# Two-layer trunk: attention, bidirectional state-space scan, gated convolution, gated feed-forward

A Trainium2 kernel in raw Bass, and a series of changes to it. Each change is traced through the code, then its result is given.

The kernel runs two layers over a resident stream `X`, and each layer walks the list `CHUNKS` of weight chunks. The sync engine loads chunks into the two halves of `W`, the scalar engine writes the rounded part `WHI`, a subtraction writes the remainder `WLO`, and the tensor engine forms the tiles in PSUM, with three products per block. Inside the `SLOTS` loop the 16 scan heads go through row sums in banks 2 and 3, decay matrices in three rotating `head_e` buffers, and `within`, `from_states` and `combine`. `TILE_BANK` gives every tile of `TILES` a PSUM bank and the number of earlier tiles in it, and `evac` counts the tiles that have been drained. All order between engines comes from semaphores, where `at(k)` means the layer number times the per-layer count, plus `k`.

## The inputs

The reference program's inputs, by name, type and shape:

~~~text
x: float32 [1, 512, 1024]
rel_table: float32 [32, 8]
norm1_g: float32 [2, 1024]
w_in: float32 [2, 1024, 5664]
q_norm_g: float32 [2, 64]
k_norm_g: float32 [2, 64]
ssd_conv_w: float32 [2, 7, 1536]
ssd_conv_b: float32 [2, 1536]
ssd_dt_bias: float32 [2, 2, 16]
ssd_a_log: float32 [2, 2, 16]
ssd_d: float32 [2, 16]
ssd_norm_g: float32 [2, 1024]
sc_conv_w: float32 [2, 3, 512]
sc_conv_b: float32 [2, 512]
w_out: float32 [2, 2048, 1024]
norm2_g: float32 [2, 1024]
ffn_w_up: float32 [2, 1024, 5632]
ffn_conv_w: float32 [2, 3, 5632]
ffn_conv_b: float32 [2, 5632]
ffn_w_down: float32 [2, 2816, 1024]
~~~

## The kernel

This version passes the check below. Parts that the changes do not touch are left out, as marked.

~~~python
import math
from contextlib import ExitStack
import numpy as np
import concourse.bass as bass
from concourse import mybir
F32, F32R = mybir.dt.float32, mybir.dt.float32r
ACT, ALU = mybir.ActivationFunctionType, mybir.AluOpType
P = 128
D_MODEL, SEQ, DEPTH = 1024, 512, 2
HEADS, HEAD_DIM = 8, 64
PATTERNS = ((128, 1), (512, 4), (2048, 16))
BUCKETS, MAX_DISTANCE = 32, 1024
SSD_HEADS, SSD_GROUPS = 16, 2
SSD_TAPS, D_FF = 7, 2816
EPS, NEG = 1e-6, -1e30
ATTN_W, SSD_W, SC_W = 512, 1024, 512
KT = D_MODEL // P
QT = SEQ // P
CHUNK = KT * P
FF_T = D_FF // P
DOWN_C = -(-FF_T // KT)
DIR = 32
REL = 2 * SEQ
TOEP = 2 * SEQ - P
COPIES = P // 8 + 7
C_XBC, C_QK, C_V, C_Z, C_SC = 0, 12, 20, 24, 32
C_DT = 44
_at = 0
def _cols(n):
    global _at
    _at += n
    return _at - n
PA_N1, PA_N2, PA_QG, PA_KG = _cols(KT), _cols(KT), _cols(1), _cols(1)
PA_CONV7, PA_D, PA_SNG = _cols(12 * 8), _cols(8), _cols(8)
PA_SC, PA_FF = _cols(4 * 4), _cols(2 * FF_T * 4)
PA_DTB, PA_ALOG = _cols(64), _cols(64)
PA_N = _at
CONSTS = ("ident", "ones", "le", "ge", "gt", "lt", "headones")
OUT_ORDER = [(m, j) for j in range(2) for m in range(6)] + [(m, j) for m in (6, 7) for j in range(2)]
XBC_ORDER = (8, 9, 10, 11, 0, 1, 2, 3, 4, 5, 6, 7)
CHUNKS = ([("qk", n) for n in range(8)] + [("dt", 0)] + [("v", j) for j in range(4)] + [("xbc", n) for n in XBC_ORDER]
          + [("sc", j) for j in range(12)] + [("z", t) for t in range(8)] + [("o1", m) for m in range(8)]
          + [("o2", m) for m in range(8)] + [("up", j) for j in range(2 * FF_T)] + [("dn", i) for i in range(DOWN_C * KT)])
NCH = len(CHUNKS)
POS = {c: i for i, c in enumerate(CHUNKS)}
SLOTS = CHUNKS[POS["sc", 0]:POS["o2", 0]]
TILES = ([("qk", n) for n in range(8)] + [("dt", 0)] + [("xbc", n) for n in XBC_ORDER] + [("sc", j) for j in range(12)]
         + [("z", t) for t in range(8)] + [("o1", m) for m in range(8)] + [("o2", h) for h in range(16)] + [("up", j) for j in range(2 * FF_T)] + [("down", m) for m in range(KT)])
def _tile_banks():
    place, used, last = {}, {0: 0, 1: 0, 7: 0}, 1
    for kind, i in TILES:
        if kind in ("xbc", "o2", "up"):
            last = (1, 7, 0)[(XBC_ORDER.index(i) if kind == "xbc" else i) % 3]
        else:
            last = 1 - last % 7
        place[kind, i] = last, used[last]
        used[last] += 1
    return place, used
TILE_BANK, BANK_USES = _tile_banks()
XBC_BANK7 = sum(TILE_BANK["xbc", n][0] == 7 for n in XBC_ORDER)
UNITS = 4 * HEADS
PAIRS = UNITS // 2
BLOCKS_BEFORE = [11 * (p + 1) // 2 for p in range(PAIRS)]
LAST_PAIR = {n: min(p for p in range(PAIRS) if BLOCKS_BEFORE[p] >= KT * n) for n in range(1, 12)}
def head_of(u):
    return 2 * (u // 8) + u % 2, u % 8 // 2
GROUP_AT = (2, 14)
ROWS_AT = {GROUP_AT[h // 8] + 3 + h % 8: h for h in range(SSD_HEADS)}
PAIR_AT = {GROUP_AT[t // 4] + 5 + 2 * (t % 4): t for t in range(SSD_HEADS // 2)}
NORMS = ("norm1", "ssd0", "ssd1", "norm2")
class Count:
    def __init__(self, handle, per, now):
        self.handle, self.per, self.now = handle, per, now
    def at(self, k):
        return self.handle, self.now[0] * self.per + k
class Steps:
    def __init__(self, eng, sem):
        self.eng, self.sem, self.n = eng, sem, 0
    def __call__(self, ins):
        ins.then_inc(self.sem, 1)
        self.n += 1
        self.eng.wait_ge(self.sem, self.n)
def build_trunk(nc, a):
    ctx = ExitStack()
    now = [0]
    def sb(name, shape, dt=F32):
        return ctx.enter_context(nc.sbuf_tensor(f"sb_{name}", shape, dt))
    def region(name, kb, *parts):
        found = {}
        for n, at, shape, dt in parts:
            assert at * 1024 + 4 * math.prod(shape[1:]) <= kb * 1024, n
            with ExitStack() as st:
                if at:
                    st.enter_context(nc.sbuf_tensor(f"pad_{n}", [P, int(at * 256)], F32))
                found[n] = st.enter_context(nc.sbuf_tensor(f"sb_{n}", shape, dt))
        sb(name, [P, int(kb * 256)])
        return found
    def sem(name, per=0):
        return Count(ctx.enter_context(nc.semaphore(name)), per, now)
    X = sb("x_stream", [P, KT, SEQ])
    CON = sb("constants", [P, len(CONSTS), P])
    con = {n: CON[:, i, :] for i, n in enumerate(CONSTS)}
    SEL = sb("selectors", [P, 64], F32R)
    PAR = sb("params", [P, DEPTH, PA_N])
    EPSC = sb("eps_columns", [P, 2])
    W = sb("w_raw", [P, 2, CHUNK])
    WHI = sb("w_hi", [P, 2, CHUNK], F32R)
    WLO = sb("w_lo", [P, 2, CHUNK], F32R)
    T = sb("t_normed", [P, 2, SEQ])
    SQ = sb("squares", [P, 2, SEQ])
    RS = sb("rstd", [P, 2, SEQ])
    RSTD, RSTD2 = RS[:, 0, :], RS[:, 1, :]
    RCOL = sb("rstd_columns", [P, QT])
    DT = sb("dt", [P, QT, 64])
    DA = sb("dt_a", [P, QT, 64])
    SM = sb("small", [P, 4, QT * 64])
    EW = sb("decays", [P, QT, P])
    WS = sb("state_weights", [P, QT, 64])
    AS = SM[:, 0, :].rearrange("p (c n) -> p c n", n=64)
    NEGMAX = sb("neg_max", [P, 4])
    DEN = sb("softmax_sums", [P, 4])
    RDEN = sb("softmax_recips", [P, 4])
# ... lines 123 to 126 left out
    HHI, HLO, SQS = rh["h_hi"], rh["h_lo"], rh["sq_ssd"]
# ... lines 128 to 147 left out
    Q, K, XC, BC, V, QKSQ = (rm[n] for n in ("q_raw", "k_raw", "xc", "bc", "v", "qk_sq"))
    PTS, S, PR, BIAS = (rm[n] for n in ("probs_t", "scores", "probs", "bias_t"))
    QHI, QLO, KHI, KLO = (rm[n] for n in ("q_high", "q_low", "k_high", "k_low"))
    XT, SIN, BT, CS, EA, CB, E = (rm[n] for n in ("x_tok", "s_in", "b_tok", "cs", "exp_cs", "cb", "e"))
    HEAD_E = (E[:, 0, :, :], E[:, 1, :, :], SQ[:, :, :])
    SCC, CX, SCA, SCP, Z = (rm[n] for n in ("sc_c", "sc_cx", "sc_acc", "sc_prod", "z"))
    FHI, FLO, FG, FV, FS, FP = (rm[n] for n in ("ff_hi", "ff_lo", "ff_gate", "ff_val", "ff_silu", "ff_prod"))
    def mixed(part, k):
        if k < 8:
            return rm[f"m{part}_{('at', 'sc')[k // 4]}"][:, k % 4, :]
        return (rh[f"m{part}_ssd0"] if k < 12 else rm[f"m{part}_ssd1"])[:, k % 4, :]
    def conv_tile(n):
        return XC[:, n, :] if n < 8 else BC[:, n - 8, :]
    BANK = ctx.enter_context(nc.psum_tensor("banks", [P, 8, SEQ], F32))
    def bank(i):
        return BANK[:, i, :]
    scratch = nc.dram_tensor("bias_rows", [HEADS, COPIES, REL], F32).ap()
# ... lines 165 to 191 left out
    dt_tr, dt_x, dt_e, dt_w, dt_ln, a_exp, dt_done, lndt_done, da_done = (
        sem(n, 1) for n in ("dt_tr", "dt_x", "dt_e", "dt_w", "dt_ln", "a_exp", "dt_done", "lndt_done", "da_done"))
    cs_mm, cs_row, cs_hi, cs_lo, cs_tr, cs_col, dec_mm, dec_exp, ws_done = (
        sem(n, 1) for n in ("cs_mm", "cs_row", "cs_hi_done", "cs_lo_done", "cs_tr", "cs_col", "dec_mm", "dec_exp", "ws_done"))
    tok_tr, tok_copied = sem("tok_tr", 10), sem("tok_copied", 10)
    cb_mm, cb_done, xs_done, st_mm, sin_done = sem("cb_mm", 2), sem("cb_done", 4), sem("xs_done", 12), sem("st_mm", 12), sem("sin_done", 12)
    ab_mm, seg_read, seg_done, e_done, ea_done, g_done, gs_done, y_mm = (
        sem(n, SSD_HEADS) for n in ("ab_mm", "seg_read", "seg_done", "e_done", "ea_done", "g_done", "gs_done", "y_mm"))
    yo_mm, y_read, t_read, z_copied, y_comb = (sem(n, 8) for n in ("yo_mm", "y_read", "t_read", "z_copied", "y_comb"))
    z_done = sem("z_done", 2)
    ff_tap, ff_silu, ff_hi, ff_lo = sem("ff_tap", 2 * FF_T), sem("ff_silu_done", FF_T), sem("ff_hi_done", FF_T), sem("ff_lo_done", FF_T)
    def head_e(h):
        return HEAD_E[h % 8 % 3]
    def par(col, n=1):
        return PAR[:, now[0], col:col + n]
    def column(d, h):
        return d * DIR + h
    def direction_chunk(j):
        d, i = j % 2, j // 2
        return d, (i if d == 0 else QT - 1 - i)
    block = ctx.enter_context(nc.Block())
    @block.sync
    def _(sp):
        x_rows = a["x_t"].rearrange("(k p) s -> p k s", p=P)
        par_rows = a["params"].rearrange("l p n -> p l n")
        def load_x(i):
            sp.dma_start(X[:, 2 * i:2 * i + 2, :], x_rows[:, 2 * i:2 * i + 2, :]).then_inc(x_landed[i].handle, 16)
        sp.dma_start(PAR[:, :, 0:PA_CONV7], par_rows[:, :, 0:PA_CONV7]).then_inc(gains_landed.handle, 16)
        load_x(0)
        def bias(h):
            rows = bass.AP(scratch.tensor, h * COPIES * REL + P - 1, [[REL - 8, P // 8], [REL - 1, 8], [1, TOEP]])
            sp.dma_start(BIAS[:, h % 4, :], rows)\
                .then_inc(bias_landed[h % 4].handle, 16)
        def load(pos, src, row, n=CHUNK):
            g = now[0] * NCH + pos
            if g >= 2:
                sp.wait_ge(w_lo.handle, g - 1)
            sp.dma_start(W[:, g % 2, 0:n], src[row, :, 0:n]).then_inc(w_landed[g % 2].handle, 16)
        for layer in range(DEPTH):
            now[0] = layer
            for pos, (kind, i) in enumerate(CHUNKS):
                if kind == "dt":
                    g = layer * NCH + pos
                    sp.wait_ge(w_lo.handle, g - 1)
                    sp.dma_start(W[:, g % 2, 0:512].rearrange("p (a n) -> p a n", a=2),
                                 a["w_dt"][2 * layer:2 * layer + 2, :, :].rearrange("a p n -> p a n"))\
# ... lines 238 to 268 left out
        for m in range(KT):
            b, k = TILE_BANK["down", m]
            sp.wait_ge(*evac[b].at(k + 1))
            sp.dma_start(out_rows[:, m, :], X[:, m, :]).then_inc(x_stored.handle, 16)
        sp.wait_ge(x_stored.handle, 16 * KT)
    @block.gpsimd
    def _(pool):
        g = nc.gpsimd
        def w_low(n):
            pool.wait_ge(w_hi.handle, n + 1)
            g.tensor_tensor(WLO[:, n % 2, :], W[:, n % 2, :], WHI[:, n % 2, :].bitcast(F32), ALU.subtract).then_inc(w_lo.handle, 1)
        def low_after(kind, i):
            n = now[0] * NCH + POS[kind, i] + 2
            if n < DEPTH * NCH:
                w_low(n)
        def sum_squares(grp):
            pool.wait_ge(*y_sq.at(4 * grp + 4))
            g.tensor_tensor(SQS[:, 0:2, :], SQS[:, 0:2, :], SQS[:, 2:4, :], ALU.add).then_inc(y_tree.handle, 1)
            pool.wait_ge(*y_tree.at(2 * grp + 1))
            g.tensor_tensor(SQS[:, 0, :], SQS[:, 0, :], SQS[:, 1, :], ALU.add).then_inc(y_tree.handle, 1)
        def scale_states(n):
            grp, j = n // 6, n % 6
            d, c = direction_chunk(j)
            col = column(d, 8 * grp)
            pool.wait_ge(*ws_done.at(1))
            pool.wait_ge(*tok_copied.at(5 * grp + 5))
            if j >= 2:
                pool.wait_ge(*st_mm.at(n - 1))
            g.tensor_tensor(SQ[:, j % 2, :].rearrange("p (h e) -> p h e", e=64), XT[:, c, :].rearrange("p (h e) -> p h e", e=64),
                            WS[:, c, col:col + 8].unsqueeze(2).to_broadcast([P, 8, 64]), ALU.mult).then_inc(xs_done.handle, 1)
        def add_directions(h):
            pool.wait_ge(*g_done.at(h + 1))
            g.tensor_tensor(head_e(h)[:, 0, :], head_e(h)[:, 0, :], head_e(h)[:, 1, :], ALU.add).then_inc(gs_done.handle, 1)
        def add_backward(t):
            pool.wait_ge(*y_read.at(t + 1))
            g.tensor_tensor(XC[:, t, 0:SEQ - P], XC[:, t, 0:SEQ - P], T[:, 1, 0:SEQ - P], ALU.add).then_inc(t_read.handle, 1)
        def gate(t):
            pool.wait_ge(*t_read.at(t + 1))
            pool.wait_ge(*z_done.at(t // 4 + 1))
            g.tensor_tensor(XC[:, t, :], XC[:, t, :], Z[:, t % 4, :], ALU.mult).then_inc(y_comb.handle, 1)
        w_low(0)
        w_low(1)
        for layer in range(DEPTH):
            now[0] = layer
            for pos in range(POS["sc", 0]):
                low_after(*CHUNKS[pos])
                if layer == 0 and CHUNKS[pos] == ("qk", 2):
                    pool.wait_ge(bias_row.handle, 2)
                    g.dma_start(scratch[:, :, :], rm["bias_row"][:, :].unsqueeze(1).to_broadcast([HEADS, COPIES, REL]))\
                        .then_inc(bias_stored.handle, 16)
            for s, (kind, i) in enumerate(SLOTS):
                low_after(kind, i)
                if kind == "sc" and i % 3 == 2:
                    t = i // 3
                    pool.wait_ge(*sc_hi.at(t + 1))
                    g.tensor_tensor(rm["ml_sc"][:, t, :], SCP[:, :], rm["mh_sc"][:, t, :].bitcast(F32), ALU.subtract)\
                        .then_inc(sc_lo.handle, 1)
                for grp in range(SSD_GROUPS):
                    if 0 <= s - GROUP_AT[grp] < 3:
                        for j in range(2):
                            scale_states(6 * grp + 2 * (s - GROUP_AT[grp]) + j)
                if s in ROWS_AT:
                    add_directions(ROWS_AT[s])
                if s in PAIR_AT:
                    add_backward(PAIR_AT[s])
                if s in (16, 17):
                    gate(2 * (s - 16))
                    gate(2 * (s - 16) + 1)
# ... lines 337 to 345 left out
            for j in range(2 * FF_T):
                low_after("up", j)
                if j % 2 == 1:
                    t = j // 2
                    pool.wait_ge(*ff_hi.at(t + 1))
                    g.tensor_tensor(FLO[:, t, :], FP[:, :], FHI[:, t, :].bitcast(F32), ALU.subtract).then_inc(ff_lo.handle, 1)
            for i in range(DOWN_C * KT):
                low_after("dn", i)
    @block.scalar
    def _(act):
        sc = nc.scalar
        def w_high(n):
            act.wait_ge(w_landed[n % 2].handle, 16 * (n // 2 + 1))
            sc.activation(WHI[:, n % 2, :], W[:, n % 2, :], ACT.Copy).then_inc(w_hi.handle, 1)
        def high_after(kind, i):
            act.wait_ge(*w_used.at(POS[kind, i] + 1))
            n = now[0] * NCH + POS[kind, i] + 2
            if n < DEPTH * NCH:
                w_high(n)
        def norm_high(norm, k):
            sc.activation(HHI[:, k, :], X[:, k, :], ACT.Copy, scale=par((PA_N1, PA_N2)[norm] + k)).then_inc(n_hi.handle, 1)
        def norm_square(norm, k):
            if k >= 2:
                act.wait_ge(*sq_added.at(7 * norm + k - 1))
            sc.activation(SQ[:, min(k, 1), :], X[:, k, :], ACT.Square).then_inc(sq_done.handle, 1)
        def first_square(k):
            sc.activation(QKSQ[:, k, :], X[:, k, :], ACT.Square).then_inc(sq_done.handle, 1)
        def root(name, src, mean_scale):
            n = NORMS.index(name)
            act.wait_ge(*ss_done.at(n + 1))
            dst = (RSTD, RSTD2, rm["rstd_ssd1"][:, :], RSTD)[n]
            sc.activation(dst, src, ACT.Ln, bias=EPSC[:, 0:1], scale=mean_scale).then_inc(ln_done.handle, 1)
            act.wait_ge(*ln_done.at(n + 1))
            sc.activation(dst, dst, ACT.Exp, scale=-0.5).then_inc(root_done.handle, 1)
        def scan_square(t):
            act.wait_ge(*y_comb.at(t + 1))
            if t >= 4:
                act.wait_ge(*ss_done.at(NORMS.index("ssd0") + 1))
            sc.activation(SQS[:, t % 4, :], XC[:, t, :], ACT.Square).then_inc(y_sq.handle, 1)
        def scan_high(t):
            act.wait_ge(*y_comb.at(t + 1))
            sc.activation(mixed("h", 8 + t), XC[:, t, :], ACT.Copy, scale=par(PA_SNG + t)).then_inc(y_hi.handle, 1)
        def qk_root_of(n):
            act.wait_ge(*qk_ss.at(n + 1))
            sc.activation(QKSQ[:, n, :], bank(6 + n % 2), ACT.Ln, bias=EPSC[:, 1 - n // 4:2 - n // 4],
                          scale=1.0 if n < 4 else 1.0 / HEAD_DIM).then_inc(qk_ln.handle, 1)
            act.wait_ge(*qk_ln.at(n + 1))
            sc.activation(QKSQ[:, n, :], QKSQ[:, n, :], ACT.Exp, scale=-0.5).then_inc(qk_root.handle, 1)
        def split_high(n):
            act.wait_ge(*qk_norm.at(n + 1))
            sc.activation((QHI, KHI)[n // 4][:, n % 4, :], (Q, K)[n // 4][:, n % 4, :], ACT.Copy).then_inc(qk_high.handle, 1)
        def centre_tap(i):
            n = XBC_ORDER[i]
            b, _ = TILE_BANK["xbc", n]
            col = PA_CONV7 + 8 * n
            act.wait_ge(*xbc_scaled.at(i + 1))
            sc.activation(conv_tile(n), bank(b), ACT.Identity, bias=par(col + 7), scale=par(col + 3)).then_inc(tap_first.handle, 1)
        def at_soft(u):
            act.wait_ge(*at_neg.at(u + 1))
            if u >= 4:
                act.wait_ge(*at_tr.at(u - 3))
            sc.activation(PR[:, u % 4, :], S[:, u % 2, :], ACT.Exp, bias=NEGMAX[:, u % 4:u % 4 + 1], scale=-1.0,
                          accum_out=DEN[:, u % 4:u % 4 + 1]).then_inc(at_exp.handle, 1)
        def at_evac(u):
            act.wait_ge(*at_tr.at(u + 1))
            if u >= 4:
                act.wait_ge(*at_pv.at(u - u % 2 - 2))
            sc.activation(PTS[:, u % 4, :, :], bank(4 + u % 2).rearrange("p (j i) -> p j i", i=P), ACT.Copy).then_inc(at_ptc.handle, 1)
        def at_out(t):
            act.wait_ge(*at_pv.at(8 * t + 8))
            sc.activation(rm["mh_at"][:, t, :], bank(6), ACT.Copy).then_inc(at_hi.handle, 1)
        act.wait_ge(eps_done.handle, 2)
        for layer in range(DEPTH):
# ... lines 419 to 432 left out
            for n in range(8):
                b, k = TILE_BANK["qk", n]
                high_after("qk", n)
                act.wait_ge(*evac[b].at(k + 1))
                sc.activation(QKSQ[:, n, :], (Q, K)[n // 4][:, n % 4, :], ACT.Square).then_inc(qk_sq.handle, 1)
                if n >= 1:
# ... lines 439 to 449 left out
            act.wait_ge(par_landed.handle, 16)
            sc.activation(SM[:, 1, :], SM[:, 1, :], ACT.Exp).then_inc(dt_e.handle, 1)
            sc.activation(par(PA_ALOG, 64), par(PA_ALOG, 64), ACT.Exp).then_inc(a_exp.handle, 1)
            sc.activation(RCOL[:, :], bank(6).rearrange("p (c n) -> p c n", n=P)[:, :, 64], ACT.Copy).then_inc(r_col.handle, 1)
            act.wait_ge(*dt_w.at(1))
# ... lines 455 to 479 left out
                if p and p % 4 == 0:
                    at_out(p // 4 - 1)
            centre_tap(11)
            at_evac(UNITS - 2)
            at_evac(UNITS - 1)
            for s, (kind, i) in enumerate(SLOTS):
                high_after(kind, i)
                if s == 0:
                    at_out(3)
                    act.wait_ge(*cs_mm.at(1))
                    sc.activation(T[0:64, 0, :], BANK[0:64, 2, :], ACT.Copy).then_inc(cs_row.handle, 1)
                    sc.activation(CS[0:64, :], BANK[0:64, 2, :], ACT.Copy).then_inc(cs_hi.handle, 1)
                    act.wait_ge(*dec_mm.at(1))
                    sc.activation(EW[:, :, :], bank(4).rearrange("p (c n) -> p c n", n=P), ACT.Exp).then_inc(dec_exp.handle, 1)
                    for b in (0, 1, 7):
                        last = max(k for (kd, _), (bk, k) in TILE_BANK.items() if kd == "xbc" and bk == b)
                        act.wait_ge(*evac[b].at(last + 1))
                    for part in (BC[:, :, :], XC[:, 0:4, :], XC[:, 4:8, :]):
                        sc.activation(part, part, ACT.Silu).then_inc(silu_done.handle, 1)
                    sc.preload_act_table_set("natural_log_exp_and_others")
                if s in GROUP_AT:
                    grp = GROUP_AT.index(s)
                    for n in range(5):
                        act.wait_ge(*tok_tr.at(5 * grp + n + 1))
                        dst = BT[:, :, :].rearrange("p c n -> p (c n)") if n == 0 else XT[:, n - 1, :]
                        sc.activation(dst, bank((2, 4, 5, 6, 7)[n]), ACT.Copy).then_inc(tok_copied.handle, 1)
                if s in ROWS_AT:
                    h = ROWS_AT[s]
                    half = slice(64 * (h % 2), 64 * (h % 2) + 64)
                    act.wait_ge(*seg_read.at(h + 1))
                    if h >= 4:
                        act.wait_ge(*y_read.at(h // 2 - 1))
                    sc.activation(EA[half, (h // 2) % 2, :, :].rearrange("p d l -> p (d l)"),
                                  BANK[half, 2:4, :].rearrange("p b s -> p (b s)")[:, P:P + 768], ACT.Exp).then_inc(ea_done.handle, 1)
                    act.wait_ge(*seg_done.at(h + 1))
                    sc.activation(head_e(h), head_e(h), ACT.Exp).then_inc(e_done.handle, 1)
                if kind == "sc" and i % 3 == 1:
                    t = i // 3
                    b, n = TILE_BANK[kind, i]
                    act.wait_ge(*evac[b].at(n + 1))
                    if t:
                        act.wait_ge(*sc_hi.at(t))
                    sc.activation(SCA[:, :], CX[:, :], ACT.Identity, bias=par(PA_SC + 4 * t + 3), scale=par(PA_SC + 4 * t + 1))\
                        .then_inc(cx_tap.handle, 1)
                if kind == "z" and i % 4 == 3:
                    for last in (i - 1, i):
                        b, n = TILE_BANK[kind, last]
                        act.wait_ge(*evac[b].at(n + 1))
                    sc.activation(Z[:, :, :], Z[:, :, :], ACT.Silu).then_inc(z_done.handle, 1)
                    sc.preload_act_table_set("natural_log_exp_and_others")
                if 20 <= s < 24:
                    scan_square(s - 20)
                    scan_high(s - 20)
                if s == 26:
                    root("ssd0", bank(6), 1.0 * SSD_GROUPS / SSD_W)
                    for t in range(4, 7):
                        scan_square(t)
            scan_square(7)
            act.wait_ge(*y_read.at(8))
            for t in range(4, 8):
                scan_high(t)
            for m in range(KT):
                if m == KT - 1:
                    act.wait_ge(*o2_first.at(KT))
                    act.wait_ge(*x_added.at(KT - 1))
                    for k in range(4, KT - 1):
                        norm_high(1, k)
# ... lines 547 to 558 left out
            for j in range(2 * FF_T):
# ... lines 560 to 569 left out
                if j % 2 == 1:
                    b, n = TILE_BANK["up", j - 1]
                    act.wait_ge(*evac[b].at(n + 1))
                    if t:
                        act.wait_ge(*ff_hi.at(t))
                    sc.activation(FS[:, :], FG[:, t % 2, :], ACT.Silu).then_inc(ff_silu.handle, 1)
            for i in range(DOWN_C * KT):
                high_after("dn", i)
                if i % DOWN_C == DOWN_C - 1 and layer + 1 < DEPTH:
                    b, n = TILE_BANK["down", i // DOWN_C]
                    act.wait_ge(*evac[b].at(n + 1))
                    now[0] = layer + 1
                    norm_high(0, i // DOWN_C)
# ... lines 583 to 585 left out
    def _(dve):
# ... lines 587 to 598 left out
        def norm_low(norm, k):
            dve.wait_ge(*n_hi.at(KT * norm + k + 1))
            v.scalar_tensor_tensor(HLO[:, k, :], X[:, k, :], par((PA_N1, PA_N2)[norm] + k), HHI[:, k, :].bitcast(F32),
                                   ALU.mult, ALU.subtract).then_inc(n_lo.handle, 1)
        def norm_add(norm, k):
            dve.wait_ge(*sq_done.at(KT * norm + k + 1))
            if k >= 2:
                dve.wait_ge(*sq_added.at(7 * norm + k - 1))
            v.tensor_tensor(SQ[:, 0, :], SQ[:, 0, :], SQ[:, 1, :], ALU.add).then_inc(sq_added.handle, 1)
        def first_add(k):
            dve.wait_ge(*sq_done.at(k + 1))
            if k >= 2:
                dve.wait_ge(*sq_added.at(k - 1))
            v.tensor_tensor(SQ[:, 0, :], SQ[:, 0, :] if k >= 2 else QKSQ[:, 0, :], QKSQ[:, k, :], ALU.add).then_inc(sq_added.handle, 1)
        def scan_low(t):
            dve.wait_ge(*y_hi.at(t + 1))
            v.scalar_tensor_tensor(mixed("l", 8 + t), XC[:, t, :], par(PA_SNG + t), mixed("h", 8 + t).bitcast(F32),
                                   ALU.mult, ALU.subtract).then_inc(y_lo.handle, 1)
        def root_ready(name):
            dve.wait_ge(*root_done.at(NORMS.index(name) + 1))
        def xbc_scale(i):
            b, _ = TILE_BANK["xbc", XBC_ORDER[i]]
            dve.wait_ge(*w_used.at(POS["xbc", XBC_ORDER[i]] + 1))
            v.tensor_tensor(bank(b), bank(b), RSTD, ALU.mult).then_inc(xbc_scaled.handle, 1)
        def tap(i, m):
# ... lines 624 to 635 left out
            if m == 5:
                ins.then_inc(evac[b].handle, 1)
            else:
                ins.then_inc(tap_done.handle, 1)
        def qk_scale(n):
            src = (Q, K)[n // 4][:, n % 4, :]
            dve.wait_ge(*qk_root.at(n + 1))
            dve.wait_ge(*evac[TILE_BANK["qk", n][0]].at(TILE_BANK["qk", n][1] + 1))
            v.scalar_tensor_tensor(src, src, par((PA_QG, PA_KG)[n // 4]), QKSQ[:, n, :], ALU.mult, ALU.mult)\
                .then_inc(qk_norm.handle, 1)
        def split_low(n):
            dve.wait_ge(*qk_high.at(n + 1))
            v.tensor_tensor((QLO, KLO)[n // 4][:, n % 4, :], (Q, K)[n // 4][:, n % 4, :], (QHI, KHI)[n // 4][:, n % 4, :].bitcast(F32),
                            ALU.subtract).then_inc(qk_low.handle, 1)
        def at_neg_max(u):
            h, qt = head_of(u)
# ... lines 652 to 658 left out
        def at_normalize(u):
            dve.wait_ge(*at_exp.at(u + 1))
            col = slice(u % 4, u % 4 + 1)
            step(v.reciprocal(RDEN[:, col], DEN[:, col]))
            v.tensor_scalar(PR[:, u % 4, :], PR[:, u % 4, :], RDEN[:, col], None, ALU.mult).then_inc(at_p.handle, 1)
        def at_low(t):
            dve.wait_ge(*at_hi.at(t + 1))
            v.tensor_tensor(rm["ml_at"][:, t, :], bank(6), rm["mh_at"][:, t, :].bitcast(F32), ALU.subtract).then_inc(at_lo.handle, 1)
        def chunks(x):
            return x.rearrange("p (c l) -> p c l", l=P)
        def seg(h):
            grp, n = h // 8, h % 8
            dve.wait_ge(*ab_mm.at(h + 1))
            if n >= 3:
                dve.wait_ge(*y_mm.at(8 * grp + 2 * ((n - 3) // 2) + 2))
# ... lines 674 to 682 left out
        def weigh(h):
            dve.wait_ge(*e_done.at(h + 1))
            v.tensor_tensor(head_e(h), head_e(h), CB[:, :, :], ALU.mult).then_inc(g_done.handle, 1)
        def combine(t):
            dve.wait_ge(*y_mm.at(2 * t + 2))
            step(v.scalar_tensor_tensor(XC[:, t, :], XC[:, t, :], par(PA_D + t), bank(6 + t % 2), ALU.mult, ALU.add))
            dve.wait_ge(*yo_mm.at(t + 1))
            dve.wait_ge(*ea_done.at(2 * t + 2))
            spans = (slice(P, SEQ), slice(0, SEQ - P))
            if t:
                dve.wait_ge(*t_read.at(t))
            for d in range(2):
                step(v.tensor_tensor(T[:, d, spans[d]], BANK[:, 4 + d, spans[d]], EA[:, t % 2, d, :], ALU.mult))
            v.tensor_tensor(XC[:, t, spans[0]], XC[:, t, spans[0]], T[:, 0, spans[0]], ALU.add).then_inc(y_read.handle, 1)
        def mask_products(grp):
            dve.wait_ge(*cb_mm.at(grp + 1))
            for d in range(2):
                v.tensor_tensor(chunks(CB[:, d, :]), chunks(bank(6)), con[("le", "ge")[d]].unsqueeze(1).to_broadcast([P, QT, P]),
                                ALU.mult).then_inc(cb_done.handle, 1)
# ... lines 702 to 716 left out
        for layer in range(DEPTH):
# ... lines 718 to 791 left out
            for s, (kind, i) in enumerate(SLOTS):
                if s == 0:
                    at_low(3)
                    dve.wait_ge(*cs_hi.at(1))
                    v.tensor_tensor(CS[64:128, :], BANK[0:64, 2, :], CS[0:64, :].bitcast(F32), ALU.subtract).then_inc(cs_lo.handle, 1)
                    dve.wait_ge(*dec_exp.at(1))
                    v.tensor_tensor(WS[:, :, :], EW[:, :, 0:64], DT[:, :, :], ALU.mult).then_inc(ws_done.handle, 1)
# ... lines 799 to 812 left out
                if kind == "sc" and i % 3 == 0:
                    dve.wait_ge(*w_used.at(POS[kind, i] + 1))
                    if s == 0:
                        dve.wait_ge(*square_done.at(1))
                    v.tensor_tensor(SCC[:, :], bank(b), RSTD2, ALU.mult).then_inc(evac[b].handle, 1)
                if kind == "sc" and i % 3 == 1:
                    b0, n0 = TILE_BANK[kind, i - 1]
                    dve.wait_ge(*w_used.at(POS[kind, i] + 1))
                    dve.wait_ge(*evac[b0].at(n0 + 1))
                    v.tensor_tensor(CX[:, :], bank(b), SCC[:, :], ALU.mult).then_inc(evac[b].handle, 1)
                if kind == "sc" and i % 3 == 2:
                    t = i // 3
                    dve.wait_ge(*w_used.at(POS[kind, i] + 1))
                    if t:
                        dve.wait_ge(*sc_lo.at(t))
                    v.tensor_tensor(bank(b), bank(b), RSTD, ALU.mult).then_inc(sca_scaled.handle, 1)
                    dve.wait_ge(*sca_scaled.at(t + 1))
                    v.tensor_tensor(SCP[:, :], bank(b), SCA[:, :], ALU.mult).then_inc(evac[b].handle, 1)
                    dve.wait_ge(*evac[b].at(n + 1))
                    v.tensor_copy(rm["mh_sc"][:, t, :], SCP[:, :]).then_inc(sc_hi.handle, 1)
                if kind == "o1":
                    dve.wait_ge(*w_used.at(POS[kind, i] + 1))
                    v.tensor_tensor(X[:, i, :], bank(b), X[:, i, :], ALU.add).then_inc(evac[b].handle, 1)
                if s in ROWS_AT:
                    weigh(ROWS_AT[s])
                if s in PAIR_AT:
                    combine(PAIR_AT[s])
                if kind == "sc" and i % 3 == 1:
                    t = i // 3
                    dve.wait_ge(*cx_tap.at(t + 1))
                    for tp, o in ((0, -1), (2, 1)):
                        lo, hi = max(0, -o), SEQ - max(0, o)
# ... lines 845 to 847 left out
                if kind == "z":
                    dve.wait_ge(*w_used.at(POS[kind, i] + 1))
                    if i < 4:
                        dve.wait_ge(*sc_lo.at(4))
                    else:
                        dve.wait_ge(*y_comb.at(i - 3))
                    v.tensor_tensor(Z[:, i % 4, :], bank(b), RSTD, ALU.mult).then_inc(evac[b].handle, 1)
                if 20 <= s < 24:
                    scan_low(s - 20)
            for t in range(4, 8):
                scan_low(t)
            dve.wait_ge(*t_read.at(8))
            for m in range(KT):
                b1, n1 = TILE_BANK["o1", m]
                dve.wait_ge(*evac[b1].at(n1 + 1))
                for half in range(2):
                    b, n = TILE_BANK["o2", 2 * m + half]
                    root_ready(f"ssd{half}")
                    dve.wait_ge(*(o2_first.at(m + 1) if half == 0 else w_used.at(POS["o2", m] + 1)))
                    if m:
                        dve.wait_ge(*(x_part.at(m) if half == 0 else x_added.at(m)))
                    v.tensor_tensor(T[:, half, :], bank(b), (RSTD2, rm['rstd_ssd1'][:, :])[half], ALU.mult).then_inc(evac[b].handle, 1)
                    dve.wait_ge(*evac[b].at(n + 1))
                    if half:
                        dve.wait_ge(*x_part.at(m + 1))
                    v.tensor_tensor(X[:, m, :], X[:, m, :], T[:, half, :], ALU.add).then_inc((x_part, x_added)[half].handle, 1)
                    if m == KT - 1 and half == 0:
                        norm_low(1, 4)
# ... lines 876 to 884 left out
            for j in range(2 * FF_T):
                t, col = j // 2, PA_FF + 4 * j
                b, n = TILE_BANK["up", j]
                acc = (FG, FV)[j % 2][:, t % 2, :]
                dve.wait_ge(*w_used.at(POS["up", j] + 1))
                v.tensor_tensor(bank(b), bank(b), RSTD, ALU.mult).then_inc(up_scaled.handle, 1)
                dve.wait_ge(*ff_tap.at(j + 1))
                step(v.scalar_tensor_tensor(acc[:, 1:SEQ], BANK[:, b, 0:SEQ - 1], par(col), acc[:, 1:SEQ], ALU.mult, ALU.add))
                v.scalar_tensor_tensor(acc[:, 0:SEQ - 1], BANK[:, b, 1:SEQ], par(col + 2), acc[:, 0:SEQ - 1], ALU.mult, ALU.add)\
                    .then_inc(evac[b].handle, 1)
                if j % 2 == 1:
                    dve.wait_ge(*evac[b].at(n + 1))
                    dve.wait_ge(*ff_silu.at(t + 1))
                    if t:
# ... lines 899 to 901 left out
            for m in range(KT):
                b, n = TILE_BANK["down", m]
                dve.wait_ge(*w_used.at(POS["dn", DOWN_C * m + DOWN_C - 1] + 1))
                v.tensor_tensor(X[:, m, :], bank(b), X[:, m, :], ALU.add).then_inc(evac[b].handle, 1)
                if layer + 1 < DEPTH:
                    now[0] = layer + 1
# ... lines 908 to 912 left out
    def _(pe):
        mm, transpose = nc.tensor.matmul, nc.tensor.transpose
        def bias_rows():
            pe.wait_ge(setup_landed.handle, 48)
            for r in range(2):
                mm(BANK[0:HEADS, 4 + r, :], rm["table"][:, :], rm["onehot"][:, 512 * r:512 * r + 512], start=True, stop=True)\
                    .then_inc(bias_mm.handle, 1)
        def products(out, whi, wlo, hhi, hlo, start, stop):
            mm(out, whi, hhi, start=start, stop=False)
            mm(out, whi, hlo, start=False, stop=False)
            return mm(out, wlo, hhi, start=False, stop=stop)
        def tile_bank(kind, i):
            b, k = TILE_BANK[kind, i]
            if now[0] or k:
                pe.wait_ge(*evac[b].at(k))
            return b
        def weights(kind, i):
            pe.wait_ge(*w_lo.at(POS[kind, i] + 1))
            return (now[0] * NCH + POS[kind, i]) % 2
        def block_of(kind, i, k, width=P):
            s = weights(kind, i) if k == 0 else (now[0] * NCH + POS[kind, i]) % 2
            b = tile_bank(kind, i) if k == 0 else TILE_BANK[kind, i][0]
            at = slice(width * k, width * k + P)
            ins = products(bank(b), WHI[:, s, at], WLO[:, s, at], HHI[:, k, :], HLO[:, k, :], k == 0, k == KT - 1)
            if k == KT - 1:
                ins.then_inc(w_used.handle, 1)
        def tile(kind, i, width=P, head=None):
            for k in range(KT):
                if k == KT // 2 and head is not None:
                    row_sums(head)
                block_of(kind, i, k, width)
        def norm_sum(norm):
            pe.wait_ge(*sq_added.at(7 * norm + 7))
            mm(bank(6), con["ones"], SQ[:, 0, :], start=True, stop=True).then_inc(ss_done.handle, 1)
# ... lines 947 to 1013 left out
            ins.then_inc(dec_mm.handle, 1)
        def to_tokens(grp):
            pe.wait_ge(*silu_done.at(2 + grp))
            if grp:
                pe.wait_ge(*y_read.at(4))
                pe.wait_ge(*ea_done.at(8))
                pe.wait_ge(*seg_done.at(8))
            else:
                pe.wait_ge(*cs_lo.at(1))
                pe.wait_ge(*cs_row.at(1))
                pe.wait_ge(*dec_exp.at(1))
                pe.wait_ge(*at_lo.at(4))
                pe.wait_ge(*evac[7].at(XBC_BANK7))
            for c in range(QT):
                ins = transpose(BANK[:, 2, P * c:P * c + P], BC[:, grp, P * c:P * c + P], con["ident"])
# ... lines 1029 to 1033 left out
        def chunk_products(grp):
            pe.wait_ge(*tok_copied.at(5 * grp + 5))
            for c in range(QT):
                at = slice(P * c, P * c + P)
                ins = mm(BANK[:, 6, at], BC[:, grp, at], BC[:, 2 + grp, at], start=True, stop=True)
            ins.then_inc(cb_mm.handle, 1)
        def chunk_state(n):
            grp, j = n // 6, n % 6
            d, c = direction_chunk(j)
            pe.wait_ge(*xs_done.at(n + 1))
            if j >= 2:
                pe.wait_ge(*sin_done.at(n - 1))
            mm(bank(4 + d), BT[:, c, :], SQ[:, j % 2, :], start=True, stop=True).then_inc(st_mm.handle, 1)
        def row_sums(h):
            if h:
                pe.wait_ge(*ea_done.at(h))
                pe.wait_ge(*seg_done.at(h))
            else:
                pe.wait_ge(*cs_lo.at(1))
                pe.wait_ge(*cs_col.at(1))
            if h % 8 == 0:
                pe.wait_ge(*tok_copied.at(5 * (h // 8) + 1))
            if h == 0:
                pe.wait_ge(sel_done.handle, 1)
            for d in range(2):
                ins = mm(bank(2 + d), SEL[:, column(d, h):column(d, h) + 1].to_broadcast([P, P]), CS[:, :], start=True, stop=True)
            ins.then_inc(ab_mm.handle, 1)
        def within(t):
            pe.wait_ge(*gs_done.at(2 * t + 2))
            if t % 4 == 0:
                pe.wait_ge(*cb_done.at(2 * (t // 4) + 2))
            if t >= 2:
                pe.wait_ge(*y_read.at(t - 1))
            for c in range(QT):
                for h in (2 * t, 2 * t + 1):
                    half = 64 * (h % 2)
                    ins = mm(BANK[half:half + 64, 6 + t % 2, P * c:P * c + P], XT[:, c, 64 * (h % 8):64 * (h % 8) + 64],
                             head_e(h)[:, 0, P * c:P * c + P], start=True, stop=True)
                    if c == QT - 1:
                        ins.then_inc(y_mm.handle, 1)
        def from_states(t):
            grp, at = t // 4, slice(P * (t % 4), P * (t % 4) + P)
            pe.wait_ge(*sin_done.at(6 * grp + 6))
            if t:
                pe.wait_ge(*y_read.at(t))
            for i in range(QT - 1):
                for d in range(2):
                    c = i + 1 if d == 0 else QT - 2 - i
                    ins = mm(BANK[:, 4 + d, P * c:P * c + P], SIN[:, d, i, at], BC[:, 2 + grp, P * c:P * c + P],
                             start=True, stop=True)
            ins.then_inc(yo_mm.handle, 1)
# ... lines 1085 to 1103 left out
        for layer in range(DEPTH):
            now[0] = layer
            for n in range(8):
                for k in range(KT):
                    if n == 0:
                        pe.wait_ge(*n_lo.at(k + 1))
                    block_of("qk", n, k)
                    if (n, k) == (1, 1):
                        if layer == 0:
                            pe.wait_ge(con_landed.handle, 16)
                        norm_sum(0)
                if n == 1 and layer == 0:
                    bias_rows()
                if n >= 1:
# ... lines 1118 to 1121 left out
            b, n = TILE_BANK["dt", 0]
            pe.wait_ge(*evac[b].at(n + 1))
            pe.wait_ge(*dt_row.at(1))
            pe.wait_ge(*qk_ln.at(7))
# ... lines 1126 to 1222 left out
def _constants():
    i, j = np.arange(P)[:, None], np.arange(P)[None, :]
    made = {"ident": i == j, "ones": i >= 0 * j, "le": i <= j, "ge": i >= j, "gt": i > j, "lt": i < j,
            "headones": i // HEAD_DIM == j // HEAD_DIM}
    return np.ascontiguousarray(np.stack([made[n] for n in CONSTS], axis=1).astype(np.float32))
def kernel(x, rel_table, norm1_g, w_in, q_norm_g, k_norm_g, ssd_conv_w, ssd_conv_b, ssd_dt_bias, ssd_a_log, ssd_d,
# ... lines 1229 to 1238 left out
    def padded(m):
        m = m.reshape(m.shape[:-1] + (2, SSD_HEADS))
        m = np.concatenate([m, np.zeros(m.shape[:-1] + (DIR - SSD_HEADS,), m.dtype)], axis=-1)
        return m.reshape(m.shape[:-2] + (2 * DIR,))
    wd = padded(wdt).reshape(DEPTH, 2, 4, P, 64).transpose(0, 1, 3, 2, 4).reshape(DEPTH * 2, P, 256)
    up = np.stack(np.split(_blocks(f(ffn_w_up), KT), 2, axis=1), axis=2)
    def columns(m):
        return m.reshape(DEPTH, m.shape[1], -1, P).transpose(0, 3, 2, 1)
    def rows(m):
        return np.broadcast_to(m[:, None, :], (DEPTH, P, m.shape[-1]))
# ... lines 1249 to 1273 left out
    aps = {n: nc.dram_tensor(n, m.shape, mybir.dt.from_np(m.dtype), kind="ExternalInput").ap() for n, m in arrays.items()}
    aps["out_t"] = nc.dram_tensor("out_t", (D_MODEL, SEQ), F32, kind="ExternalOutput").ap()
# ... lines 1276 to 1279 left out
~~~

## The check

Each version is built for the chip and then run in the instruction-level simulator with its race detector on. The run must end, and the outputs must be finite and agree with the reference within bounds. A version can fail by a data race (a PSUM bank conflict among them), a semaphore race, a deadlock, NaN or inf, wrong values, a read of memory that it has not written, or a refusal by the build. The simulator fills memory that was never written with NaN and refuses most reads of bytes that still belong to an earlier tile.

## Change 1, to the kernel above

This one passes the check and is taken as given; some later changes start from it.

~~~diff
--- before.py
+++ after.py
@@ -279,6 +279,8 @@
             g.tensor_tensor(WLO[:, n % 2, :], W[:, n % 2, :], WHI[:, n % 2, :].bitcast(F32), ALU.subtract).then_inc(w_lo.handle, 1)
         def low_after(kind, i):
             n = now[0] * NCH + POS[kind, i] + 2
+            if (kind, i) == ("o2", 0):
+                pool.wait_ge(w_lo.handle, n)
             if n < DEPTH * NCH:
                 w_low(n)
         def sum_squares(grp):
@@ -317,7 +319,6 @@
                     g.dma_start(scratch[:, :, :], rm["bias_row"][:, :].unsqueeze(1).to_broadcast([HEADS, COPIES, REL]))\
                         .then_inc(bias_stored.handle, 16)
             for s, (kind, i) in enumerate(SLOTS):
-                low_after(kind, i)
                 if kind == "sc" and i % 3 == 2:
                     t = i // 3
                     pool.wait_ge(*sc_hi.at(t + 1))
@@ -483,6 +484,22 @@
             at_evac(UNITS - 2)
             at_evac(UNITS - 1)
             for s, (kind, i) in enumerate(SLOTS):
+                if s in ROWS_AT:
+                    h = ROWS_AT[s]
+                    half = slice(64 * (h % 2), 64 * (h % 2) + 64)
+                    act.wait_ge(*seg_read.at(h + 1))
+                    if h >= 4:
+                        act.wait_ge(*y_read.at(h // 2 - 1))
+                    sc.activation(EA[half, (h // 2) % 2, :, :].rearrange("p d l -> p (d l)"),
+                                  BANK[half, 2:4, :].rearrange("p b s -> p (b s)")[:, P:P + 768], ACT.Exp).then_inc(ea_done.handle, 1)
+                    act.wait_ge(*seg_done.at(h + 1))
+                    sc.activation(head_e(h), head_e(h), ACT.Exp).then_inc(e_done.handle, 1)
+                if s and SLOTS[s - 1] in (("z", 3), ("z", 7)):
+                    for last in (SLOTS[s - 1][1] - 1, SLOTS[s - 1][1]):
+                        b, n = TILE_BANK["z", last]
+                        act.wait_ge(*evac[b].at(n + 1))
+                    sc.activation(Z[:, :, :], Z[:, :, :], ACT.Silu).then_inc(z_done.handle, 1)
+                    sc.preload_act_table_set("natural_log_exp_and_others")
                 high_after(kind, i)
                 if s == 0:
                     at_out(3)
@@ -503,16 +520,6 @@
                         act.wait_ge(*tok_tr.at(5 * grp + n + 1))
                         dst = BT[:, :, :].rearrange("p c n -> p (c n)") if n == 0 else XT[:, n - 1, :]
                         sc.activation(dst, bank((2, 4, 5, 6, 7)[n]), ACT.Copy).then_inc(tok_copied.handle, 1)
-                if s in ROWS_AT:
-                    h = ROWS_AT[s]
-                    half = slice(64 * (h % 2), 64 * (h % 2) + 64)
-                    act.wait_ge(*seg_read.at(h + 1))
-                    if h >= 4:
-                        act.wait_ge(*y_read.at(h // 2 - 1))
-                    sc.activation(EA[half, (h // 2) % 2, :, :].rearrange("p d l -> p (d l)"),
-                                  BANK[half, 2:4, :].rearrange("p b s -> p (b s)")[:, P:P + 768], ACT.Exp).then_inc(ea_done.handle, 1)
-                    act.wait_ge(*seg_done.at(h + 1))
-                    sc.activation(head_e(h), head_e(h), ACT.Exp).then_inc(e_done.handle, 1)
                 if kind == "sc" and i % 3 == 1:
                     t = i // 3
                     b, n = TILE_BANK[kind, i]
@@ -521,23 +528,19 @@
                         act.wait_ge(*sc_hi.at(t))
                     sc.activation(SCA[:, :], CX[:, :], ACT.Identity, bias=par(PA_SC + 4 * t + 3), scale=par(PA_SC + 4 * t + 1))\
                         .then_inc(cx_tap.handle, 1)
-                if kind == "z" and i % 4 == 3:
-                    for last in (i - 1, i):
-                        b, n = TILE_BANK[kind, last]
-                        act.wait_ge(*evac[b].at(n + 1))
-                    sc.activation(Z[:, :, :], Z[:, :, :], ACT.Silu).then_inc(z_done.handle, 1)
-                    sc.preload_act_table_set("natural_log_exp_and_others")
                 if 20 <= s < 24:
                     scan_square(s - 20)
                     scan_high(s - 20)
+                if s == 25:
+                    act.wait_ge(*y_read.at(8))
+                    for t in range(4, 7):
+                        scan_high(t)
                 if s == 26:
+                    scan_high(7)
                     root("ssd0", bank(6), 1.0 * SSD_GROUPS / SSD_W)
                     for t in range(4, 7):
                         scan_square(t)
             scan_square(7)
-            act.wait_ge(*y_read.at(8))
-            for t in range(4, 8):
-                scan_high(t)
             for m in range(KT):
                 if m == KT - 1:
                     act.wait_ge(*o2_first.at(KT))
@@ -614,6 +617,11 @@
             dve.wait_ge(*y_hi.at(t + 1))
             v.scalar_tensor_tensor(mixed("l", 8 + t), XC[:, t, :], par(PA_SNG + t), mixed("h", 8 + t).bitcast(F32),
                                    ALU.mult, ALU.subtract).then_inc(y_lo.handle, 1)
+        def low_after(kind, i):
+            n = now[0] * NCH + POS[kind, i] + 2
+            dve.wait_ge(w_hi.handle, n + 1)
+            dve.wait_ge(w_lo.handle, n)
+            v.tensor_tensor(WLO[:, n % 2, :], W[:, n % 2, :], WHI[:, n % 2, :].bitcast(F32), ALU.subtract).then_inc(w_lo.handle, 1)
         def root_ready(name):
             dve.wait_ge(*root_done.at(NORMS.index(name) + 1))
         def xbc_scale(i):
@@ -835,6 +843,7 @@
                     v.tensor_tensor(X[:, i, :], bank(b), X[:, i, :], ALU.add).then_inc(evac[b].handle, 1)
                 if s in ROWS_AT:
                     weigh(ROWS_AT[s])
+                low_after(kind, i)
                 if s in PAIR_AT:
                     combine(PAIR_AT[s])
                 if kind == "sc" and i % 3 == 1:
@@ -854,8 +863,9 @@
                     v.tensor_tensor(Z[:, i % 4, :], bank(b), RSTD, ALU.mult).then_inc(evac[b].handle, 1)
                 if 20 <= s < 24:
                     scan_low(s - 20)
-            for t in range(4, 8):
-                scan_low(t)
+                if s == 25:
+                    for t in range(4, 8):
+                        scan_low(t)
             dve.wait_ge(*t_read.at(8))
             for m in range(KT):
                 b1, n1 = TILE_BANK["o1", m]
@@ -1047,7 +1057,7 @@
         def row_sums(h):
             if h:
                 pe.wait_ge(*ea_done.at(h))
-                pe.wait_ge(*seg_done.at(h))
+                pe.wait_ge(*seg_read.at(h))
             else:
                 pe.wait_ge(*cs_lo.at(1))
                 pe.wait_ge(*cs_col.at(1))
@@ -1108,7 +1118,7 @@
                     if n == 0:
                         pe.wait_ge(*n_lo.at(k + 1))
                     block_of("qk", n, k)
-                    if (n, k) == (1, 1):
+                    if (n, k) == (1, 1 if layer else 3):
                         if layer == 0:
                             pe.wait_ge(con_landed.handle, 16)
                         norm_sum(0)
~~~

## Change 2, on top of change 1

~~~diff
--- before.py
+++ after.py
@@ -195,8 +195,9 @@
         sem(n, 1) for n in ("cs_mm", "cs_row", "cs_hi_done", "cs_lo_done", "cs_tr", "cs_col", "dec_mm", "dec_exp", "ws_done"))
     tok_tr, tok_copied = sem("tok_tr", 10), sem("tok_copied", 10)
     cb_mm, cb_done, xs_done, st_mm, sin_done = sem("cb_mm", 2), sem("cb_done", 4), sem("xs_done", 12), sem("st_mm", 12), sem("sin_done", 12)
-    ab_mm, seg_read, seg_done, e_done, ea_done, g_done, gs_done, y_mm = (
-        sem(n, SSD_HEADS) for n in ("ab_mm", "seg_read", "seg_done", "e_done", "ea_done", "g_done", "gs_done", "y_mm"))
+    ab_mm, seg_read, seg_done, e_done, ea_done, g_done, y_mm = (
+        sem(n, SSD_HEADS) for n in ("ab_mm", "seg_read", "seg_done", "e_done", "ea_done", "g_done", "y_mm"))
+    gs_done = sem("gs_done", SSD_HEADS // 2)
     yo_mm, y_read, t_read, z_copied, y_comb = (sem(n, 8) for n in ("yo_mm", "y_read", "t_read", "z_copied", "y_comb"))
     z_done = sem("z_done", 2)
     ff_tap, ff_silu, ff_hi, ff_lo = sem("ff_tap", 2 * FF_T), sem("ff_silu_done", FF_T), sem("ff_hi_done", FF_T), sem("ff_lo_done", FF_T)
@@ -328,7 +329,7 @@
                     if 0 <= s - GROUP_AT[grp] < 3:
                         for j in range(2):
                             scale_states(6 * grp + 2 * (s - GROUP_AT[grp]) + j)
-                if s in ROWS_AT:
+                if s in ROWS_AT and ROWS_AT[s] % 2 == 0:
                     add_directions(ROWS_AT[s])
                 if s in PAIR_AT:
                     add_backward(PAIR_AT[s])
@@ -1069,17 +1070,18 @@
                 ins = mm(bank(2 + d), SEL[:, column(d, h):column(d, h) + 1].to_broadcast([P, P]), CS[:, :], start=True, stop=True)
             ins.then_inc(ab_mm.handle, 1)
         def within(t):
-            pe.wait_ge(*gs_done.at(2 * t + 2))
+            pe.wait_ge(*gs_done.at(t + 1))
+            pe.wait_ge(*g_done.at(2 * t + 2))
             if t % 4 == 0:
                 pe.wait_ge(*cb_done.at(2 * (t // 4) + 2))
             if t >= 2:
                 pe.wait_ge(*y_read.at(t - 1))
             for c in range(QT):
-                for h in (2 * t, 2 * t + 1):
+                for h, d in ((2 * t, 0), (2 * t + 1, 0), (2 * t + 1, 1)):
                     half = 64 * (h % 2)
                     ins = mm(BANK[half:half + 64, 6 + t % 2, P * c:P * c + P], XT[:, c, 64 * (h % 8):64 * (h % 8) + 64],
-                             head_e(h)[:, 0, P * c:P * c + P], start=True, stop=True)
-                    if c == QT - 1:
+                             head_e(h)[:, d, P * c:P * c + P], start=d == 0, stop=d == h % 2)
+                    if c == QT - 1 and d == h % 2:
                         ins.then_inc(y_mm.handle, 1)
         def from_states(t):
             grp, at = t // 4, slice(P * (t % 4), P * (t % 4) + P)
~~~

It limits `add_directions` to even heads, halves the per-layer count of `gs_done`, and has `within` accumulate both directions of each odd head in PSUM. Two things are to be checked: whether the odd head's two matmuls accumulate in bank `6 + t % 2` undisturbed by the even head's `start=True`, and whether the `gs_done` and `g_done` waits cover every `head_e(h)` half that `within` reads.

In `within(t)` the even head has `half` 0 and writes partitions 0 to 63 of bank `6 + t % 2`; the odd head writes 64 to 127. For each `c` the order is (2t, 0) and (2t+1, 0) with `start=True`, then (2t+1, 1) with `start=False` on the same 128 columns. The Trainium skill, page "PSUM — Partial Sum Buffer", says that a starting matmul clears written bits, not data, over its bank in the 32-partition quadrants it writes. The even head clears quadrants 0 and 1 only, and the next `c` clears the odd head's bits after its earlier columns are summed. The odd sum stays intact.

`add_directions` runs for 8 even heads, matching `SSD_HEADS // 2`, so `gs_done.at(t + 1)` means head 2t is summed. `g_done.at(2 * t + 2)` follows `weigh(2t+1)`, which writes both halves of the odd head. The odd `y_mm` increment sits on the d = 1 matmul, so the `n >= 3` wait in `seg` covers both reads before reuse. Between groups, `to_tokens(1)` waits on `y_read.at(4)`, behind `y_mm` 8. Every half is covered.

Verdict: it passes the check.

Result: the version passed the check.

## Change 3, on top of change 1

~~~diff
--- before.py
+++ after.py
@@ -50,7 +50,7 @@
     place, used, last = {}, {0: 0, 1: 0, 7: 0}, 1
     for kind, i in TILES:
         if kind in ("xbc", "o2", "up"):
-            last = (1, 7, 0)[(XBC_ORDER.index(i) if kind == "xbc" else i) % 3]
+            last = (1, 7, 0)[{"xbc": XBC_ORDER.index(i) if kind == "xbc" else 0, "o2": i, "up": i + 1}[kind] % 3]
         else:
             last = 1 - last % 7
         place[kind, i] = last, used[last]
@@ -1027,7 +1027,7 @@
             if grp:
                 pe.wait_ge(*y_read.at(4))
                 pe.wait_ge(*ea_done.at(8))
-                pe.wait_ge(*seg_done.at(8))
+                pe.wait_ge(*seg_read.at(8))
             else:
                 pe.wait_ge(*cs_lo.at(1))
                 pe.wait_ge(*cs_row.at(1))
~~~

It rotates the bank order of the `up` tiles by one step and has `to_tokens(1)` wait on `seg_read.at(8)` in place of `seg_done.at(8)`. Two things are to be checked: whether `seg_read.at(8)` follows the last Vector read of the bank that the transposes overwrite, and whether every `up` tile's matmuls wait on the `evac` count of that bank's previous tile.

Above the changed line `to_tokens(1)` waits on `y_read.at(4)`, raised by `combine(3)` after `y_mm.at(8)`. `within(3)` raises that after `gs_done.at(8)`; `add_directions(7)` waits on `g_done.at(8)`, `weigh(7)` on `e_done.at(8)`, and the scalar `Exp` of head 7 on `seg_done.at(8)`. The transposes into bank 2 therefore still follow everything the dropped wait covered, Vector's reads for heads 0 to 7 included. `seg_read.at(8)` is reachable, because the kept `ea_done.at(8)` already stands behind it on the scalar engine.

The `o2` tiles 13, 14 and 15 lie in banks 7, 0 and 1. The `up` tiles 0, 1 and 2 now take 7, 0 and 1, and each later tile j takes the bank of j - 3. `_tile_banks` stores the number of earlier tiles of that bank as `k`, and `tile_bank` waits on `evac[b].at(k)` before the first product. Vector raises `evac[b]` once per tile, with `b` from the same table. Tiles 0, 1 and 2 thus wait for `o2` 13, 14 and 15, and tile j for `up` j - 3, so no bank is overwritten early.

Verdict: it passes the check.

Result: the version passed the check.

## Change 4, on top of change 2

~~~diff
--- before.py
+++ after.py
@@ -50,7 +50,7 @@
     place, used, last = {}, {0: 0, 1: 0, 7: 0}, 1
     for kind, i in TILES:
         if kind in ("xbc", "o2", "up"):
-            last = (1, 7, 0)[(XBC_ORDER.index(i) if kind == "xbc" else i) % 3]
+            last = (1, 7, 0)[{"xbc": XBC_ORDER.index(i) if kind == "xbc" else 0, "o2": i, "up": i + 1}[kind] % 3]
         else:
             last = 1 - last % 7
         place[kind, i] = last, used[last]
@@ -320,6 +320,7 @@
                     g.dma_start(scratch[:, :, :], rm["bias_row"][:, :].unsqueeze(1).to_broadcast([HEADS, COPIES, REL]))\
                         .then_inc(bias_stored.handle, 16)
             for s, (kind, i) in enumerate(SLOTS):
+                low_after(kind, i)
                 if kind == "sc" and i % 3 == 2:
                     t = i // 3
                     pool.wait_ge(*sc_hi.at(t + 1))
@@ -329,7 +330,7 @@
                     if 0 <= s - GROUP_AT[grp] < 3:
                         for j in range(2):
                             scale_states(6 * grp + 2 * (s - GROUP_AT[grp]) + j)
-                if s in ROWS_AT and ROWS_AT[s] % 2 == 0:
+                if s in ROWS_AT:
                     add_directions(ROWS_AT[s])
                 if s in PAIR_AT:
                     add_backward(PAIR_AT[s])
~~~

It rotates the bank order of the `up` tiles, calls `low_after` in GpSimd's `SLOTS` loop, and runs `add_directions` for every head. Two things are to be checked: whether each chunk's `WLO` is written and `w_lo` raised exactly once across GpSimd and Vector, and whether `within` counts each direction of an odd head once, with `gs_done` matching its `SSD_HEADS // 2` per layer.

`POS["sc", 0]` is 25, so `low_after` at slot 0 handles chunk 27, held in half 1 of `W`. Before it GpSimd has raised `w_lo` 27 times, for chunks 0 to 26. Now GpSimd and Vector both call `low_after("sc", 0)`. GpSimd's `w_low(27)` waits on `w_hi` reaching 28; Vector's copy waits on that and on `w_lo` reaching 27. Neither waits for the other, and both read `W[:, 1, :]`.

GpSimd's increment alone takes `w_lo` to 28. The load of chunk 29 fills the same half of `W` behind `sp.wait_ge(w_lo.handle, g - 1)`, which is 28, so it starts while Vector's subtraction may still be reading chunk 27. No wait orders that DMA write against Vector's read: a data race on `W`, harmful on a chip too.

The second place is broken as well. `gs_done` rises 16 times per layer against a per-layer 8, and `add_directions` on an odd head folds d = 1 into half 0, although `within` adds d = 1 itself. The first odd head comes at slot 6, after the race at slot 0.

Verdict: it fails with a data race.

Result: the version failed with a data race.

~~~text
RaceCondition: Single-core race (core 0)
READ(sb_w_raw) without proper synchronization with prior op WRITE(sb_w_raw) that updates w_landed1 to 240, but this READ only waited on w_landed1 >= 224. The prior op is SDMA packets on HWDGE queue of SP (qSPDynamicHW) engines 0,1,2,3,4,5,6,7,8,9,10,11,12,13,14,15 (#47 on engine 0).
Prior Instruction I-133 :  SP DMACopy wait:S[w_lo]>=28 out=[dt.float32@sb_w_raw_set+1024:[[2048, 128], [1, 1024]]] in=[dt.float32@w_in_set+4718592:[[1024, 128], [1, 1024]]] queue=qSPDynamicHW mode=Copy oob_is_err=True cce_op=AluOpType.bypass single_packet=False ant_dge_precooked=True  update:S[w_landed1]+=16
[cut]
~~~
